# A change to a kernel

A Trainium2 kernel in raw Bass. Each change is traced through the code before it is run; then its result is given, and at the end why.

## The inputs

From the reference program:

~~~python
D_MODEL = 1024
BATCH = 1
SEQ = 256
DEPTH = 1
CHUNK = 64
D_POOL = D_MODEL // 2
POOL_WINDOWS = (2, 4, 8, 16)
POOL_GROUPS = len(POOL_WINDOWS)
POOL_GROUP_DIM = D_POOL // POOL_GROUPS
D_CONV = D_MODEL // 2
CONV_WIDTH = 3
D_IN = D_POOL + 3 * D_CONV + 2 * D_MODEL
N_KEYS = 128
N_EXPERTS = N_KEYS * N_KEYS
PEER_HEADS = 8
PEER_QUERY_DIM = 256
PEER_HALF = PEER_QUERY_DIM // 2
PEER_TOPK = 16
PEER_TOKEN_BLOCK = 128
RMS_EPS = 1e-6
DEPTH_2 = 2
N_A_LAYERS = DEPTH_2 // 2
N_B_LAYERS = DEPTH_2 - N_A_LAYERS
MEM_LEN = 256
MEM_HEADS = 4
MEM_HEAD_DIM = 64
MEM_W = MEM_HEADS * MEM_HEAD_DIM
MIX_W = D_MODEL
MAIN_W = MIX_W - MEM_W
GLA_HEADS = 4
GLA_DV = MAIN_W // GLA_HEADS
GLA_DK = GLA_DV // 2
GLA_RANK = 16
GLA_GATE_NORM = 16.0
GLA_CHUNK = 16
NSA_HEADS = 12
NSA_GROUPS = 4
NSA_HEAD_DIM = MAIN_W // NSA_HEADS
NSA_REP = NSA_HEADS // NSA_GROUPS
CMP_BLOCK = 32
CMP_STRIDE = 16
CMP_HIDDEN = 128
SEL_BLOCK = 64
SEL_TOPK = 16
WINDOW = 512
Q_BLOCK = 64
REL_BUCKETS = 32
def setup_inputs(seed=0):
    out = dict(first_inputs(seed))
    for name, value in second_inputs(seed + 1).items():
        if name != "x":
            out[name + "_2"] = value
    return out
def setup_inputs(seed=0):
    import zlib
    import numpy as np
    out = dict(_drawn_inputs(seed))
    spreads = {}
    factors = {'pool_scale': 3.101,
     'norm_mix_2': 5.157,
     'norm_mem_2': 8.0,
     'norm_ffn_2': 4.96,
     'conv_b_2': 8.0,
     'gla_b_gate_2': 8.0,
     'gla_out_norm_2': 8.0,
     'kv_norm_2': 8.0,
     'cmp_pos_2': 20.031,
     'cmp_b1_2': 200.0,
     'cmp_b2_2': 200.0,
     'final_norm_2': 22.917,
     'rel_bias_2': 3.903}
    for name, (base, spread) in spreads.items():
        noise = np.random.default_rng([zlib.crc32(name.encode()), seed]).standard_normal(out[name].shape)
        drawn = base * np.exp(spread * noise) if base else spread * noise
        out[name] = jnp.asarray(drawn.astype(out[name].dtype))
    for name, factor in factors.items():
        out[name] = (out[name] * factor).astype(out[name].dtype)
    return out
~~~

## The kernel

This version passes the check below. Parts that the changes do not touch are left out, as marked.

~~~python
import concourse.bass as bass
from concourse import mybir
from contextlib import ExitStack
S = 256
D = 1024
KT = D // 128
TT = S // 128
HEADS, TOPK, NKEYS = 8, 16, 128
UNITS = TT * HEADS
NBUF = 8
DEEP = 4
PAIRS = TOPK // 2
RING = 4
SLOT = 24 * 128
FT = 2816 // 128
PLAIN = 3
SEVEN = FT - PLAIN
GH, DK, DV = 4, 96, 192
LEVELS = 9
# ... lines 20 to 27 stand in the diff
SLOT0 = {}
_n = 0
for _name, _c, _w in STREAM:
# ... lines 31 to 38 stand in the diff
          ("gla_p2", 2, DVE_), ("gla_v1", 1, ACT_), ("gla_p3", 2, DVE_), ("gla_p4", 2, DVE_), ("gla_v2", 1, ACT_), ("gla_p5", 2, DVE_),
          ("gla_p6", 2, DVE_), ("gla_v3", 1, ACT_), ("gla_p7", 2, DVE_), ("gla_p8", 1, DVE_), ("gla_g0", 1, ACT_), ("gla_g1", 1, ACT_),
          ("gla_ms", 2, DVE_), ("gla_g2", 1, ACT_), ("gla_g3", 1, ACT_), ("wout0", 4, DVE_),
          ("mean_f0", 1, DVE_), ("ffn0", PLAIN, DVE_), ("mean_kv", 1, DVE_), ("kvc", 2, ACT_), ("nsamq", 1, ACT_), ("nsagl", 1, ACT_),
          ("cmp_hid", 1, ACT_), ("nsaq0", 1, ACT_), ("cmp_out", 1, DVE_), ("nsaq1", 1, ACT_), ("nsaq2", 1, ACT_),
          ("kvs0", 1, ACT_), ("cmp_s", 1, DVE_), ("kvs1", 1, ACT_), ("kvs2", 1, ACT_), ("cmp_pT", 1, ACT_), ("kvs3", 1, ACT_),
          ("wout1", 4, DVE_), ("mean_f1", 1, DVE_), ("ffn1", PLAIN, DVE_), ("mean_out", 1, DVE_)]
GROUP0, TAKER, TAKEN = {}, [], []
for _name, _c, _e in GROUPS:
    GROUP0[_name] = len(TAKER)
    for _ in range(_c):
        TAKER.append(_e)
        TAKEN.append(TAKER.count(_e))
USED = []
for _name, _c, _w in STREAM:
# ... lines 54 to 60 stand in the diff
        elif _name == "mix":
            USED.append(("group", GROUP0["mix"] + 2 * _s + 2))
        elif _name in ("glalr", "glamq"):
            USED.append(("group", GROUP0["gla_" + _name[3:]] + 1))
        elif _name == "glaqk":
            USED.append(("group", GROUP0["gla_qk1"] + _s if _s else GROUP0["gla_qk0"] + 1))
# ... lines 67 to 75 left out
for _name, _w in [("g_ffn", 8), ("g_final", 8), ("norm_mix", 16), ("norm_mem", 16), ("norm_ffn", 16),
                  ("kv_norm", 8), ("final_norm", 8), ("pool_scale", 4), ("conv_w", 12), ("ffn_w", 264), ("ffn_b", 88),
                  ("b_gate", 4), ("out_norm", 2), ("cmp_b1", 2), ("cmp_b2k", 1), ("cmp_b2v", 64), ("group_w", 512),
                  ("cmp_w2k", 128), ("cmp_w2v", 64), ("w_gate_up", 384), ("rel", 12)]:
# ... lines 80 to 84 left out
for _name, _w in [("ident", 128), ("mean_d", 128), ("mean_dv", 128), ("iota", 16), ("seen", 2), ("g_mix", 8), ("flips", 6 * NC), ("own", 6)]:
# ... lines 86 to 90 left out
        self.eng, self.sem, self.n, self.at = eng, sem, 0, None
# ... lines 92 to 103 left out
def program(nc, a, out):
# ... lines 105 to 108 left out
    with ctx:
        def sb(name, shape, dt=f32):
            return ctx.enter_context(nc.sbuf_tensor(name, shape, dt))
        def sem(name):
            return ctx.enter_context(nc.semaphore(name))
        wring = sb("wring", [128, RING, SLOT])
        xT = sb("xT", [128, KT, S])
        hT = sb("hT", [128, KT, S])
# ... lines 117 to 122 left out
        rstd = sb("rstd", [128, S])
# ... lines 124 to 144 left out
        def C(name, w, rows=128):
            return cst[0:rows, CST[name]:CST[name] + w]
        def P(name, i=0, w=1, rows=128):
            return prm[0:rows, PRM[name] + i:PRM[name] + i + w]
        ident = C("ident", 128)
        phase()
        sq = take(KT, S)
        memT = take(KT, S)
# ... lines 153 to 158 left out
        zc = take(12, S)
        cu = take(4, 2 + S)
        cy = take(4, S)
        convT = take(4, S)
        zg = take(16, S)
# ... lines 164 to 170 stand in the diff
        G = take(NBUF, 2 * D)
        diag = take(4, 2, 128)
        wk = take(2, 128)
# ... lines 174 to 186 left out
        gsum = take(DEEP)
        ginv = take(DEEP)
        gate = take(DEEP, 16)
# ... lines 190 to 195 stand in the diff
        sq_both, sq_fin = memn
        phase()
        sqC = take(KT, S)
# ... lines 199 to 212 left out
        pairs = take(3, GH, 128)
# ... lines 214 to 243 left out
        kvc = take(4, S)
# ... lines 245 to 262 left out
        mm, ms, mr = take(2, 2), take(2, 2), take(2, 2)
# ... lines 264 to 276 left out
        bank = [ctx.enter_context(nc.psum_tensor(f"bank{b}", [128, 512], f32)) for b in range(4)]
        wide = ctx.enter_context(nc.psum_tensor("wide", [128, 4, 512], f32))
        x_in = [sem("x_in0"), sem("x_in1")]
        prm_in = sem("prm_in")
        loaded = sem("loaded")
        more_in = sem("more_in")
        ends_in = sem("ring_ends_in")
        late = sem("late")
        w_full = [sem(f"w_full{r}") for r in range(RING)]
        d_full = [sem(f"d_full{r}") for r in range(RING)]
        group_full = sem("group_full")
        freed = {ACT_: sem("freed_by_act"), DVE_: sem("freed_by_dve")}
        zeroed = sem("zeroed")
        fence = {e: sem(f"fence_{e}") for e in ("pool", "dve")}
        squared = sem("squared")
        rooted = sem("rooted")
        normed = sem("normed")
        gained, folded, scaled = sem("gained"), sem("squares_folded"), sem("scaled_by_rstd")
        sact, sdve = sem("act_steps"), sem("dve_steps")
        pool_done, conv_done = sem("pool_done"), sem("conv_done")
# ... lines 297 to 302 stand in the diff
        peer_out = sem("peer_out")
        v_low, low_out, turned_back = sem("v_low_half"), sem("low_half_out"), sem("turned_back")
        gained0, scaled0, sq_done, fin_done = sem("gained_mix0"), sem("scaled_mix0"), sem("squares_both"), sem("squares_fin")
        onehot_in, bias_dram = sem("onehot_in"), sem("bias_dram")
        g_l, g_cs, g_dif, g_exp, g_qk, g_done, g_sq, g_out = [sem(n) for n in (
            "gate_logs", "gate_sums", "gla_to_middle", "gla_decay", "gla_decayed", "gla_summed", "gla_squared", "gla_out")]
        a_s, a_m, a_e, a_p, a_t, a_c, a_o, a_done = [sem(n) for n in (
            "att_scores", "att_max", "att_exp", "att_probs", "att_turned", "att_probsT", "att_sum", "att_out")]
        f_lin, f_conv, f_silu, f_hid, f_down, f_sum = [sem(n) for n in (
            "ffn_lin", "ffn_conv", "ffn_silu", "ffn_hidden", "ffn_down", "ffn_summed")]
        c_moved, c_b, c_v, c_e, c_x, c_p = [sem(n) for n in (
            "cmp_windows_moved", "cmp_hidden_bias", "cmp_values", "cmp_shifted", "cmp_exp", "cmp_probs")]
        n_s, n_m, n_e, n_p, n_t, n_c, n_o, n_done = [sem(n) for n in (
            "nsa_scores", "nsa_max", "nsa_exp", "nsa_probs", "nsa_turned", "nsa_probsT", "nsa_sum", "nsa_out")]
        w_sums, h_sums, prod, kept, joined = [sem(n) for n in (
            "weight_sums", "hidden_sums", "products", "products_kept", "products_joined")]
        stored = sem("stored")
# ... lines 320 to 322 left out
        NSA = [(m, base, tt) for m in range(6) for base in range(2) for tt in range(TT)]
        LATE = 16 * 11
        def nsa_head(m, base):
            return (2 * (m // 3) + base) * 3 + m % 3
# ... lines 327 to 333 stand in the diff
            for h in range(2):
                sp.dma_start(xT[:, 4 * h:4 * h + 4, :], a["xT"][:, 4 * h:4 * h + 4, :]).then_inc(x_in[h], 16)
                if h == 0:
                    sp.dma_start(cst[:], a["cst"]).then_inc(loaded, 16)
            for name, slots, width in STREAM:
                n0 = SLOT0[name]
                def load(slot, s, more=0):
                    if name == "glalr":
                        sp.wait_ge(dots, TOPK * UNITS - 28)
                    elif name == "glaqk" and slot == 1:
                        sp.wait_ge(dots, TOPK * UNITS - 2)
                    if n0 + s >= RING:
                        kind, count = USED[n0 + s - RING]
                        sp.wait_ge(group_full if kind == "group" else prod, more + count)
                    sp.dma_start(wring[:, (n0 + s) % RING, 0:width], a[name][slot]).then_inc(w_full[(n0 + s) % RING], 16)
                if name in ("ffn0", "ffn1"):
                    layer = int(name == "ffn1")
                    def load_up(s):
                        kind, count = USED[n0 + s - RING]
                        sp.wait_ge(group_full if kind == "group" else prod, count)
                        r = (n0 + s) % RING
                        sp.dma_start(wring[:, r, 0:2048], a[name][s][:, 0:2048]).then_inc(w_full[r], 16)
                    def load_down(s):
# ... lines 357 to 360 left out
                        else:
                            sp.wait_ge(group_full, USED[n0 + s - RING][1])
                        r = (n0 + s) % RING
                        sp.dma_start(wring[:, r, 2048:SLOT], a[name][s][:, 2048:SLOT]).then_inc(d_full[r], 16)
# ... lines 365 to 374 left out
                for s in range(RING if rounds else 0):
                    load(s, s)
                    if name == "win" and s == 1:
                        sp.dma_start(prm[:], a["prm"]).then_inc(prm_in, 16)
                if name == "win":
                    sp.dma_start(memT, a["memT"]).then_inc(more_in, 16)
                    sp.dma_start(invcnt, a["invcnt"]).then_inc(more_in, 16)
# ... lines 382 to 388 stand in the diff
                    with sp.Fori(0, rounds - 1) as i:
                        for s in range(2 * RING, 3 * RING):
                            load(i * RING + s, s, i * RING)
                for s in range(RING * (rounds + 1) if rounds else 0, slots):
                    load(s, s)
            for n in range(4):
                sp.wait_ge(normed, 8 * 10 + 2 * n + 2)
                sp.dma_start(out[:, 2 * n:2 * n + 2, :], hT[:, 2 * n:2 * n + 2, :]).then_inc(stored, 16)
            sp.wait_ge(stored, 64)
        @block.gpsimd
        def _(pool):
# ... lines 400 to 410 left out
            def fold(sq_, before):
                for n in range(1, 4):
                    pool.wait_ge(squared, before + n + 1)
                    if n > 1:
                        pool.wait_ge(folded, fold.n)
                    nc.gpsimd.tensor_tensor(sq_[:, 0:2, :], sq_[:, 0:2, :], sq_[:, 2 * n:2 * n + 2, :], ALU.add).then_inc(folded, 1)
                    fold.n += 1
# ... lines 418 to 434 left out
            def hidden_sums(layer, norms):
                b11, b12, b21, b22 = [hT[:, 4 * kh:4 * kh + 4, 128 * t:128 * t + 128] for kh in range(2) for t in range(2)]
                t1, t2, t3, t4 = [hsum[:, q] for q in range(4)]
                pool.wait_ge(normed, norms)
# ... lines 439 to 452 left out
            fold(sq, 0)
            fold(sqm, 4)
            pool.wait_ge(freed[ACT_], TAKEN[GROUP0["bias"] + 1])
            pool.dma_start(a["rows"], tb).then_inc(bias_dram, 16)
# ... lines 457 to 464 stand in the diff
                T_ = slice(128 * t, 128 * t + 128)
                pool.wait_ge(added, adds)
                pool.wait_ge(gained0, gains)
                nc.gpsimd.tensor_tensor(sq_fin[:, :, T_], xT[:, :, T_], xT[:, :, T_], ALU.mult).then_inc(fin_done, 1)
# ... lines 469 to 474 left out
            pool.wait_ge(normed, 40)
# ... lines 476 to 504 left out
        def _(act):
            steps = Steps(act, sact)
            def copy(o, i, scale=1.0, func=ACT.Copy, bias=None):
                kw = {"bias": bias} if bias is not None else {}
                return nc.scalar.activation(o, i, func, scale=scale, **kw)
            def full(stage, i=0):
                act.wait_ge(group_full, GROUP0[stage] + i + 1)
                return bank[(GROUP0[stage] + i) % 4]
            def halves(b, rows=128):
                return b[0:rows, :].rearrange("p (a t) -> p a t", a=2)
            def square(o, i, wait, at):
                for n in range(4):
                    act.wait_ge(wait, at[n])
                    copy(o[:, 2 * n:2 * n + 2, :], i[:, 2 * n:2 * n + 2, :], func=ACT.Square).then_inc(squared, 1)
            def root(stage, i=0, rows=128, n=S):
                b = full(stage, i)[0:rows, 0:n]
                copy(b, b, func=ACT.Sqrt, bias=eps[0:rows]).then_inc(rooted, 1)
# ... lines 522 to 528 left out
            for i in range(8):
# ... lines 530 to 541 left out
                copy(dst, halves(b)).then_inc(freed[ACT_], 1)
            with act.Fori(0, 2) as i:
                for s in range(4):
                    act.wait_ge(group_full, i * 4 + (GROUP0["win"] + s + 5))
# ... lines 546 to 550 left out
                    .then_inc(freed[ACT_], 1)
            for i in range(2):
                b = full("poolmap", i)
                for j in range(2):
# ... lines 555 to 572 stand in the diff
            def both(t, k):
# ... lines 574 to 591 stand in the diff
                        steps.join()
                    for k in (2 * p, 2 * p + 1):
                        ins = both(0, k)
# ... lines 595 to 610 stand in the diff
                    n = u * PAIRS + p
                    if n == UNITS * PAIRS - 1:
                        for e in range(2):
                            act.wait_ge(dots, 2 * n + 1 + e)
# ... lines 615 to 627 left out
                    if u == HEADS and p == 0:
                        act.wait_ge(v_used, HEADS * TOPK)
# ... lines 630 to 640 left out
            def expo(J):
# ... lines 642 to 644 left out
                for j in range(2):
                    src = wide[:, J % 2, j * S:(j + 1) * S]
# ... lines 647 to 873 left out
        def _(dve):
            steps = Steps(dve, sdve)
            V = nc.vector
            def full(stage, i=0):
                dve.wait_ge(group_full, GROUP0[stage] + i + 1)
                return bank[(GROUP0[stage] + i) % 4]
            def halves(b, rows=128):
                return b[0:rows, :].rearrange("p (a t) -> p a t", a=2)
            def norm(stage, src, outs):
# ... lines 883 to 895 left out
            def inverse(stage):
                b = full(stage)
                norm.n += 1
                dve.wait_ge(rooted, norm.n)
                V.reciprocal(rstd[:], b[:, 0:S]).then_inc(freed[DVE_], 1)
                dve.wait_ge(freed[DVE_], TAKEN[GROUP0[stage]])
# ... lines 902 to 904 left out
            def finish(dst, src, col):
                for k in range(KT):
                    V.scalar_tensor_tensor(out=dst[:, k, :], in0=src[:, k, :], scalar=col[:, k:k + 1], in1=rstd[:],
                                           op0=ALU.mult, op1=ALU.mult).then_inc(normed, 1)
# ... lines 909 to 928 left out
            src = zp[0]
            for g in range(4):
# ... lines 931 to 936 left out
                src = dst
# ... lines 938 to 949 left out
            V.tensor_tensor(convT, cy, zc[:, 4:8, :], ALU.mult).then_inc(conv_done, 1)
            dve.wait_ge(freed[ACT_], TAKEN[GROUP0["poolmap"] + 1])
            dve.wait_ge(conv_done, 1)
            for m in range(KT):
# ... lines 954 to 956 left out
                V.tensor_tensor(mixtmp[:, m % 2], halves(b), zg.rearrange("p (g k) t -> p g k t", g=2)[:, :, m, :],
                                ALU.mult).then_inc(freed[DVE_], 1)
                dve.wait_ge(freed[DVE_], TAKEN[GROUP0["mix"] + m])
                V.tensor_tensor(mT[:, m, :], mixtmp[:, m % 2, 0, :], mixtmp[:, m % 2, 1, :], ALU.add).then_inc(mixed, 1)
            def add_groups(stage, dst, col):
                for i in range(4):
                    b = full(stage, i)
                    V.tensor_tensor(xT[:, 2 * i:2 * i + 2, :], halves(b), xT[:, 2 * i:2 * i + 2, :], ALU.add)\
                        .then_inc(added, 1)
                    add_groups.n += 1
                    dve.drain().then_inc(freed[DVE_], 1)
                    dve.wait_ge(added, add_groups.n)
# ... lines 969 to 979 stand in the diff
            def select(u, step):
                k = u % DEEP
                t, h = divmod(u, HEADS)
                src = [scores[:, u, p * NKEYS:(p + 1) * NKEYS] for p in range(2)]
                flat, flat_w = cand.rearrange("p a b -> p (a b)"), cw.rearrange("p a b -> p (a b)")
                oh = [onehot[:, p, :].rearrange("p (k i) -> p k i", k=16) for p in range(2)]
                if step == 0:
                    dve.wait_ge(freed[ACT_], TAKEN[score_group(t, h)])
# ... lines 988 to 1041 left out
            def weigh(u):
                k = u % DEEP
                for r in range(TOPK):
# ... lines 1045 to 1060 left out
                    if u * PAIRS + p == UNITS * PAIRS - 1:
                        dve.wait_ge(gelu, u * PAIRS + p + 1 + r % 2)
                        V.tensor_tensor(wv[:, k, r:r + 1], act2[:, p % 2, r % 2:r % 2 + 1], gate[:, k, r:r + 1], ALU.mult).then_inc(wts, 1)
                    elif r % 2:
# ... lines 1065 to 1070 stand in the diff
                        add_back(r // 2 - 2, full("peer_back", r // 2 - 2))
                    if u == HEADS and r in (9, 11):
                        gain0(r // 2 - 4)
            def keep_sum(t):
                dve.wait_ge(v_used, HEADS * TOPK * (t + 1))
                V.tensor_copy(peer_o[:, t, 512:1024], wide[:, 3, :]).then_inc(peer_out, 1)
            def add_back(n, b):
                t, k = divmod(n, 2)
                o = xT[:, 4 * k:4 * k + 4, t * 128:t * 128 + 128]
                V.tensor_tensor(o, b[:].rearrange("p (k q) -> p k q", k=4), o, ALU.add).then_inc(added, 1)
                add_groups.n += 1
                if n < 2:
                    dve.drain().then_inc(freed[DVE_], 1)
            def gain0(n):
                t, k4 = divmod(n, 2)
                dve.wait_ge(added, 5 + n)
# ... lines 1087 to 1095 stand in the diff
                    dve.wait_ge(h2_ready, 2)
                weigh(u)
            keep_sum(1)
# ... lines 1099 to 1104 left out
            V.tensor_tensor(b[0:16, 0:S], b[0:16, 0:S], rstd[0:16, :], ALU.mult).then_inc(scaled0, 1)
            finish(hT, xT, fin[:, 2, :])
            b = full("gla_qk0")
            V.tensor_tensor(halves(b, DK), halves(b, DK), rstd[0:DK, :].unsqueeze(1).broadcast_to([DK, 2, S]), ALU.mult).then_inc(scaled0, 1)
# ... lines 1109 to 1113 left out
            for n in range(2):
                V.tensor_tensor_scan(cs[n].rearrange("p h t -> p (h t)"), reset[:, n, :], xg.rearrange("p h t -> p (h t)"),
                                     0.0, ALU.mult, ALU.add).then_inc(g_cs, 1)
# ... lines 1117 to 1136 left out
            def maxi(J):
# ... lines 1138 to 1140 left out
                src = wide[:, J % 2, :].rearrange("p (a s) -> p a s", a=2)
# ... lines 1142 to 1199 left out
            add_groups("wout0", xgF, P("norm_ffn", 0, 8))
# ... lines 1201 to 1204 left out
            def ffn(stage, layer):
# ... lines 1206 to 1208 left out
                def tap(j, k, tap_, c):
# ... lines 1210 to 1216 left out
                    src = bank[(g0 + k) % 4][:, c * S:c * S + S - sh] if plain else fu[:, k % 2, c, 0:S - sh]
# ... lines 1218 to 1374 left out
            add_groups("wout1", xgF, P("norm_ffn", 8, 8))
# ... lines 1376 to 1382 left out
        def _(pe):
            MM = nc.tensor.matmul
            def begin(stage, i=0):
                g = GROUP0[stage] + i
                if g >= 4:
                    pe.wait_ge(freed[TAKER[g - 4]], TAKEN[g - 4])
                return bank[g % 4]
            def slot(name, i):
                n = SLOT0[name] + i
                pe.wait_ge(w_full[n % RING], 16 * (n // RING + 1))
                return wring[:, n % RING, :]
            def mean(stage, src, before):
                b = begin(stage)
                for k in range(KT):
                    if k % 2 == 0:
                        pe.wait_ge(squared, before + k // 2 + 1)
                    ins = MM(b[:, 0:S], C("mean_d", 128), src[:, k, :], start=k == 0, stop=k == KT - 1)
                ins.then_inc(group_full, 1)
            def raw(w, src, b, before, mean=None):
                for k in range(KT):
                    pe.wait_ge(gained, before + k + 1)
                    for m in range(2):
                        ins = MM(b[:, m * S:(m + 1) * S], w[:, (m * KT + k) * 128:(m * KT + k + 1) * 128], src[:, k, :],
                                 start=k == 0 and m == 0, stop=k == KT - 1 and m == 1)
# ... lines 1407 to 1417 stand in the diff
                for m in range(tiles):
                    for k in range(kt):
                        if norms is not None and m == 0:
                            pe.wait_ge(normed, norms + k + 1)
                        ins = MM(b[0:rows, m * S:(m + 1) * S], w[:, (m * kt + k) * width:(m * kt + k) * width + rows],
                                 src[:, k, :], start=k == 0, stop=k == kt - 1)
                return ins
            def done(ins, stage=None):
                ins.then_inc(group_full, 1)
# ... lines 1427 to 1457 left out
            pe.wait_ge(freed[ACT_], TAKEN[GROUP0["poolmap"] + 1])
            for i in range(4):
                w = slot("mix", i)
                for j in range(2):
                    m = 2 * i + j
                    b = begin("mix", m)
                    for br, src in enumerate((poolT, convT)):
                        for k in range(4):
                            o = ((j * 2 + br) * 4 + k) * 128
# ... lines 1467 to 1486 stand in the diff
                    ins = MM(b[:, m * S:(m + 1) * S], w[:, (m * KT + k) * 128:(m * KT + k + 1) * 128],
                             src[:, k, :], start=k == 0, stop=k == KT - 1)
                return ins
            def values_half(w, src, b, t):
                for k in range(KT):
# ... lines 1492 to 1517 stand in the diff
                elif u == HEADS and p in (1, 2):
                    done(back(p - 1, begin("peer_back", p - 1)))
                elif u == HEADS + 2 and p == 1:
                    mean_both(0, begin("mean_mix0"), 4)
                elif u == UNITS - 1 and p == 0:
# ... lines 1523 to 1539 left out
            def lead(stage, b, w, rows, m, t):
                for k in range(KT):
                    if t and stage == "gla_lr":
                        pe.wait_ge(gained0, 8 + k + 1)
                    ins = MM(b[0:rows, m * S + 128 * t:m * S + 128 * t + 128],
# ... lines 1545 to 1582 stand in the diff
                    if u == HEADS - 1 and p == PAIRS - 1:
                        pe.wait_ge(dots, HEADS * TOPK)
                        token_rows(1)
                    if u == HEADS and p == 0:
# ... lines 1587 to 1655 left out
            def score(J):
                layer, kind, h, tt = JOBS[J]
                _, _, _, _, _, _, mq = job_bufs(layer)
                if J - 2 >= (0 if layer == 0 else JOBS1.start):
                    pe.wait_ge(a_m, J - 1)
                    pe.wait_ge(a_e, J - 1)
                for j in range(2):
                    lo = 64 * (h % 2)
                    ins = MM(wide[:, J % 2, j * S:(j + 1) * S], mq[lo:lo + 64, h // 2, j * 128:(j + 1) * 128],
                             memk[lo:lo + 64, layer, h // 2, :], start=True, stop=True)
                ins.then_inc(a_s, 1)
# ... lines 1667 to 1737 left out
            for i in range(4):
                b = begin("wout0", i)
                w = slot("wout0", i)
                for m in range(2):
                    for n, k in enumerate((8, 9, 0, 1, 2, 3, 4, 5, 6, 7)):
# ... lines 1743 to 1745 left out
                        src = gout[:, k, :] if k < 8 else moT[:, k - 8, :]
# ... lines 1747 to 1844 left out
            for kind in range(2):
                for l in range(LH):
                    v = kvx[:, 0, 2 * kind, l:l + 1]
                    win = bass.AP(v.tensor, v.offset, [list(v.ap[0]), [4 * (S + 16), 2], [S + 16, 2], [16, 17]])
# ... lines 1849 to 1905 left out
            def wout1(n, half):
# ... lines 1907 to 1912 left out
                src = naT[:, k, :] if k < 6 else moT1[:, k - 6, :]
# ... lines 1914 to 1989 left out
def layout(i):
# ... lines 1991 to 1994 left out
    L = {}
    L["xT"] = i["x"][0].T.reshape(KT, 128, S).transpose(1, 0, 2)
    L["memT"] = i["mem_2"][0].T.reshape(KT, 128, S).transpose(1, 0, 2)
    L["win"] = pack(i["w_in"][0])
    br = np.stack([w.reshape(4, 128, KT, 128).transpose(2, 1, 0, 3) for w in (i["w_branch_pool"][0], i["w_branch_conv"][0])], 2)
# ... lines 2000 to 2007 stand in the diff
    gw = i["gla_w_in_2"][0]
    L["glaqk"] = pack(gw[:, 0:768], DK)
    L["glag"] = pack(gw[:, 1536:2304], DK)
    L["glamq"] = pack(gw[:, 2320:2576])
    L["glalr"] = moving(gw[:, 2304:2320])
# ... lines 2013 to 2075 left out
    L["invcnt"] = np.tile(np.stack([1.0 / np.minimum(t + 1, w) for w in (2, 4, 8, 16)]).astype(f)[None], (128, 1, 1))
    L["reset"] = np.tile(np.stack([np.arange(GH * S) % n != 0 for n in (16, S)]).astype(f)[None], (DK, 1, 1))
    half = lambda n: r // (1 << n)
# ... lines 2079 to 2089 left out
def kernel(**inputs):
# ... lines 2091 to 2097 left out
    a["rows"] = nc.dram_tensor("rows_dram", (12, 896), f32, kind="Internal").ap()
# ... lines 2099 to 2104 left out
~~~

## The check

Each version is built for the chip and then run in the instruction-level simulator with its race detector on. The run must end, and the outputs must be finite and agree with the reference within bounds. A version can fail by a data race, a semaphore race, a deadlock, NaN or inf, wrong values, a read of memory that it has not written, or a refusal by the build. The simulator fills memory that was never written with NaN and refuses most reads of bytes that still belong to an earlier tile.

## Change 1, to the kernel above

~~~diff
--- before.py
+++ after.py
@@ -20,8 +20,7 @@
 NC = (S - 32) // 16 + 1
 EPS = 1e-6
 ACT_, DVE_ = "act", "dve"
-STREAM = [("win", 16, 2048), ("mix", 4, 2048), ("wout", 4, 2048), ("wqa", 1, 2048), ("wqb", 1, 2048),
-          ("wqc", 1, 2048), ("wqd", 4, 2048),
+STREAM = [("win", 16, 2048), ("mix", 4, 2048), ("wout", 4, 2048), ("wq", 7, 2048),
           ("memkv", 4, 2048), ("glalr", 1, 128), ("glaqk", 4, 1536), ("glamq", 1, 2048), ("glav", 2, 3072), ("glag", 4, 1536),
           ("wout0", 4, 2560), ("ffn0", FT, 3072), ("kvc", 2, 2048), ("nsamq", 1, 2048), ("nsagl", 1, 288), ("nsaq", 3, 2048), ("kvs", 4, 2048),
           ("wout1", 4, 2048), ("ffn1", FT, 3072)]
@@ -31,8 +30,11 @@
     SLOT0[_name] = _n
     _n += _c
 GROUPS = [("mean_x", 1, DVE_), ("wina", 4, ACT_), ("mean_mem", 1, DVE_), ("win", 12, ACT_), ("bias", 2, ACT_), ("poolmap", 2, ACT_), ("mix", 8, DVE_),
-          ("wout", 4, DVE_), ("mean_ffn", 1, DVE_), ("wqa", 1, DVE_), ("scores_a", 1, ACT_),
-          ("wqb", 1, ACT_), ("scores_b", 1, ACT_), ("wqc", 2, ACT_), ("scores_c", 2, ACT_), ("wqd", 4, ACT_), ("scores_d", 4, ACT_),
+          ("wout", 4, DVE_), ("mean_ffn", 1, DVE_), ("wqa", 1, DVE_), ("scores_a", 1, ACT_), ("woutb", 3, DVE_),
+          ("wqb", 1, ACT_), ("scores_b", 1, ACT_), ("woutc", 1, DVE_), ("wqc", 1, ACT_), ("mean_ffn1", 1, DVE_), ("scores_c", 1, ACT_),
+          ("wq3", 1, ACT_), ("scores_3", 1, ACT_), ("wq4", 1, ACT_), ("wqb1", 1, ACT_), ("scores_4", 1, ACT_),
+          ("wq5", 1, ACT_), ("wqc1", 1, ACT_), ("scores_5", 1, ACT_), ("wq6", 1, ACT_), ("wqa1", 1, ACT_), ("scores_6", 1, ACT_),
+          ("wq7", 1, ACT_), ("scores_ab1", 1, ACT_), ("scores_7", 1, ACT_), ("scores_c1", 1, ACT_),
           ("memkv", 4, ACT_),
           ("peer_back", 2, DVE_), ("gla_lr", 1, ACT_), ("mean_mix0", 1, DVE_), ("gla_qk0", 1, ACT_),
           ("gla_gate", 2, ACT_), ("mean_fin", 1, DVE_), ("gla_qk1", 3, ACT_), ("gla_p0", 2, DVE_), ("gla_v0", 1, ACT_), ("gla_mq", 1, ACT_), ("gla_p1", 2, DVE_),
@@ -54,7 +56,11 @@
     for _s in range(_c):
         if _name == "win":
             USED.append(("group", GROUP0["wina"] + _s + 1 if _s < 4 else GROUP0["win"] + _s - 3))
-        elif _name in ("wqa", "wqb", "wqc", "wqd", "wout", "wout0", "wout1", "memkv", "kvc", "nsamq", "nsagl"):
+        elif _name == "wq":
+            USED.append(("group", GROUP0[("wqb1", "wqc1", "wq3", "wq4", "wq5", "wq6", "wq7")[_s]] + 1))
+        elif _name == "wout":
+            USED.append(("group", GROUP0["woutb"] + _s + 1 if _s < 3 else GROUP0["woutc"] + 1))
+        elif _name in ("wout0", "wout1", "memkv", "kvc", "nsamq", "nsagl"):
             USED.append(("group", GROUP0[_name] + _s + 1))
         elif _name in ("nsaq", "kvs"):
             USED.append(("group", GROUP0[f"{_name}{_s}"] + 1))
@@ -164,7 +170,7 @@
         mixtmp = take(2, 2, S)
         onehots = take(896, rows=33)
         tb = take(896, rows=12)
-        mT = zc[:, 0:KT, :]
+        mT = memT
         xg0 = zg[:, 0:KT, :]
         phase(4 * KT * S)
         scores = take(UNITS, 2 * NKEYS)
@@ -190,6 +196,7 @@
         dot = take(DEEP, 16)
         act2 = take(2, 2)
         wv = take(DEEP, 16)
+        T0, T1 = slice(0, 128), slice(128, 256)
         qTa = arena[:, 0:16 * S].rearrange("p (a b) -> p a b", b=S)
         peer_o = arena[:, 0:TT * D].rearrange("p (a b) -> p a b", b=D)
         xgm = arena[:, 2048:4096].rearrange("p (k t) -> p k t", t=S)
@@ -297,6 +304,7 @@
         mixed = sem("mixed")
         added = sem("added")
         h2_ready = sem("h2_ready")
+        added_t1, squared_t1, normed_t1 = sem("added_t1"), sem("squared_t1"), sem("normed_t1")
         idx_ready, fs_ready, gexp_ready = sem("idx_ready"), sem("fs_ready"), sem("gexp_ready")
         g_full = [sem(f"g_full{b}") for b in range(NBUF)]
         dots, gelu, wts, diags, v_used = sem("dots"), sem("gelu"), sem("wts"), sem("diags"), sem("v_used")
@@ -327,7 +335,7 @@
         def job_bufs(layer):
             return (attE, attP, attm, atts, attr, moT, gmq) if layer == 0 else (mE, mP, mm, ms, mr, moT1, nmq)
         def score_group(t, h):
-            return GROUP0["scores_" + "abccdddd"[h]] + (0 if h < 2 else t if h < 4 else 2 * (h // 2 - 2) + t)
+            return GROUP0["scores_" + (f"{h}" if h > 2 else "abc"[h] if t == 0 else "c1" if h == 2 else "ab1")]
         block = ctx.enter_context(nc.Block())
         @block.sync
         def _(sp):
@@ -382,7 +390,7 @@
                     for r in range(2):
                         sp.dma_start(wring[:, r, 2048:SLOT], a["keys"][:, r]).then_inc(ends_in, 16)
                     for r in range(2):
-                        sp.dma_start(wring[:, 2 + r, 2048:SLOT], a["wqt"][:, r]).then_inc(ends_in, 16)
+                        sp.dma_start(wring[:, 2 + r, 2048:SLOT], a["wqa"][:, r]).then_inc(ends_in, 16)
                 if rounds:
                     for s in range(RING, 2 * RING):
                         load(s, s)
@@ -457,8 +465,12 @@
             pool.dma_start(a["turned"],
                            tb[:, 512:896].unsqueeze(1).broadcast_to([12, 128, 384])).then_inc(bias_dram, 16)
             pool.wait_ge(bias_dram, 32)
-            fold(sq, 8)
-            pool.wait_ge(normed, 32)
+            for n in range(1, 4):
+                pool.wait_ge(squared, 9 + n)
+                if n > 1:
+                    pool.wait_ge(folded, fold.n)
+                nc.gpsimd.tensor_tensor(sq[:, 0:2, T0], sq[:, 0:2, T0], sq[:, 2 * n:2 * n + 2, T0], ALU.add).then_inc(folded, 1)
+                fold.n += 1
             for u in range(UNITS):
                 gather(u)
             def squares_fin(t, adds, gains):
@@ -555,18 +567,25 @@
                     ins = copy(poolT[:, 2 * i + j, :], b[:, j * S:(j + 1) * S], scale=P("pool_scale", 2 * i + j))
                 ins.then_inc(freed[ACT_], 1)
             act.preload_act_table(ACT.Sqrt)
-            square(sq, xT, added, [1, 2, 3, 4])
-            root("mean_ffn")
-            def queries(i, b):
-                copy(qTa[:, 2 * i:2 * i + 2, :], halves(b)).then_inc(freed[ACT_], 1)
+            for n in range(4):
+                act.wait_ge(added, n + 1)
+                copy(sq[:, 2 * n:2 * n + 2, T0], xT[:, 2 * n:2 * n + 2, T0], func=ACT.Square).then_inc(squared, 1)
+            root("mean_ffn", n=128)
+            def square_t1(n):
+                act.wait_ge(added_t1, n + 1)
+                copy(sq[:, 2 * n:2 * n + 2, T1], xT[:, 2 * n:2 * n + 2, T1], func=ACT.Square).then_inc(squared_t1, 1)
+            def queries(h, b):
+                copy(qTa[:, 2 * h:2 * h + 2, :], halves(b)).then_inc(freed[ACT_], 1)
+            def queries_half(h, t, b):
+                copy(qTa[:, 2 * h:2 * h + 2, 128 * t:128 * t + 128], b[:, 0:256].rearrange("p (a t) -> p a t", a=2))\
+                    .then_inc(freed[ACT_], 1)
+            def scores_half(u, b, n=1):
+                copy(scores[:, u:u + n, :], b[:, 0:256 * n].rearrange("p (a t) -> p a t", a=n)).then_inc(freed[ACT_], 1)
             def exps(u):
                 k = u % DEEP
                 act.wait_ge(fs_ready, u + 1)
                 nc.scalar.activation(gexp[:, k, :], fs[:, k, :], ACT.Exp, bias=negm[:, k:k + 1],
                                      accum_out=gsum[:, k:k + 1]).then_inc(gexp_ready, 1)
-            def keep_scores(stage, i, t, c):
-                u = t * HEADS + 2 * c
-                copy(scores[:, u:u + 2, :], halves(full(stage, i))).then_inc(freed[ACT_], 1)
             def memory(i):
                 dst = memv[:, i // 2] if i % 2 else memk[:, i // 2]
                 copy(dst, halves(full("memkv", i))).then_inc(freed[ACT_], 1)
@@ -574,18 +593,21 @@
                 return copy(sq_both[:, k, 128 * t:128 * t + 128], xT[:, k, 128 * t:128 * t + 128], func=ACT.Square,
                             scale=fin[:, 1, k:k + 1])
             def evict(u, p):
-                if u < 2 and p == 5:
-                    queries(5 + 2 * u, full("wqd", 1 + 2 * u))
-                elif u == 1 and p == 1:
-                    queries(6, full("wqd", 2))
-                elif (u, p) in ((1, 7), (2, 1)):
-                    c = 2 if u == 1 else 3
-                    for t in range(TT):
-                        keep_scores("scores_d", 2 * (c - 2) + t, t, c)
-                elif u in (2, 3) and p == 5:
-                    memory(2 * (u - 2))
-                elif u in (3, 4) and p == 2:
-                    memory(2 * (u - 3) + 1)
+                if u == 0 and p == 5:
+                    queries(3, full("wq3"))
+                elif 1 <= u <= 4 and p == 4:
+                    queries(u + 3, full(f"wq{u + 3}"))
+                elif 1 <= u <= 3 and p == 6:
+                    h = (1, 2, 0)[u - 1]
+                    queries_half(h, 1, full(("wqb1", "wqc1", "wqa1")[u - 1]))
+                elif u == 4 and p == 6:
+                    scores_half(HEADS, full("scores_ab1"), 2)
+                elif u <= 4 and p == 7:
+                    keep_head(f"scores_{u + 3}", u + 3)
+                elif u == 5 and p == 2:
+                    scores_half(HEADS + 2, full("scores_c1"))
+                elif (u, p) in KEPT_AT:
+                    memory(KEPT_AT.index((u, p)))
                 elif u == HEADS + 1 and p < 4:
                     if p == 0:
                         act.wait_ge(added, 6)
@@ -595,16 +617,18 @@
                     ins.then_inc(sq_done, 1)
             def keep_head(stage, h):
                 copy(scores.rearrange("p (t h) n -> p t h n", t=TT)[:, :, h, :], halves(full(stage))).then_inc(freed[ACT_], 1)
-            keep_head("scores_a", 0)
-            queries(1, full("wqb"))
-            keep_head("scores_b", 1)
+            KEPT_AT = [(5, 7), (6, 5), (7, 3), (7, 7)]
+            scores_half(0, full("scores_a"))
+            for n in range(3):
+                square_t1(n)
+            queries_half(1, 0, full("wqb"))
+            scores_half(1, full("scores_b"))
+            square_t1(3)
+            queries_half(2, 0, full("wqc"))
+            root("mean_ffn1", n=128)
+            scores_half(2, full("scores_c"))
             exps(0)
-            for i in range(2):
-                queries(2 + i, full("wqc", i))
             exps(1)
-            for t in range(TT):
-                keep_scores("scores_c", t, t, 1)
-            queries(4, full("wqd", 0))
             for u in range(UNITS):
                 k = u % DEEP
                 for p in range(PAIRS):
@@ -969,11 +993,34 @@
                     for k in range(2 * i, 2 * i + 2):
                         gain(dst, xT, col, k)
             add_groups.n = 0
-            add_groups("wout", xg0, P("g_ffn", 0, 8))
-            inverse("mean_ffn")
-            V.tensor_tensor(qTa[:, 0:2, :], halves(full("wqa")), rstd[:].unsqueeze(1).broadcast_to([128, 2, S]), ALU.mult)\
+            def halves_of(b):
+                return b[:, 0:256].rearrange("p (a t) -> p a t", a=2)
+            def inverse_half(stage, T_):
+                b = full(stage)
+                norm.n += 1
+                dve.wait_ge(rooted, norm.n)
+                V.reciprocal(rstd[:, T_], b[:, 0:128]).then_inc(freed[DVE_], 1)
+                dve.wait_ge(freed[DVE_], TAKEN[GROUP0[stage]])
+            def finish_half(T_, ks, sem_):
+                for k in ks:
+                    V.scalar_tensor_tensor(out=hT[:, k, T_], in0=xT[:, k, T_], scalar=P("g_ffn", k), in1=rstd[:, T_],
+                                           op0=ALU.mult, op1=ALU.mult).then_inc(sem_, 1)
+            for i in range(4):
+                V.tensor_tensor(xT[:, 2 * i:2 * i + 2, T0], halves_of(full("wout", i)), xT[:, 2 * i:2 * i + 2, T0], ALU.add)\
+                    .then_inc(added, 1)
+                add_groups.n += 1
+                dve.drain().then_inc(freed[DVE_], 1)
+                dve.wait_ge(added, add_groups.n)
+                for k in range(2 * i, 2 * i + 2):
+                    V.tensor_scalar(xg0[:, k, T0], xT[:, k, T0], P("g_ffn", k), None, ALU.mult).then_inc(gained, 1)
+            inverse_half("mean_ffn", T0)
+            V.tensor_tensor(qTa[:, 0:2, T0], halves_of(full("wqa")), rstd[:, T0].unsqueeze(1).broadcast_to([128, 2, 128]), ALU.mult)\
                 .then_inc(freed[DVE_], 1)
-            finish(hT, xT, P("g_ffn", 0, 8))
+            finish_half(T0, range(0, 4), normed)
+            def add_t1(n):
+                b = full("woutb", n) if n < 3 else full("woutc")
+                V.tensor_tensor(xT[:, 2 * n:2 * n + 2, T1], halves_of(b), xT[:, 2 * n:2 * n + 2, T1], ALU.add).then_inc(added_t1, 1)
+                dve.drain().then_inc(freed[DVE_], 1)
             def join():
                 steps.join()
                 dve.sem_inc(fence["dve"])
@@ -1065,6 +1112,13 @@
                         dve.wait_ge(gelu, u * PAIRS + p + 1)
                         V.tensor_tensor(wv[:, k, 2 * p:2 * p + 2], act2[:, p % 2, :], gate[:, k, 2 * p:2 * p + 2],
                                         ALU.mult).then_inc(wts, 1)
+                    if u == 0 and r == 2:
+                        inverse_half("mean_ffn1", T1)
+                    if u == 0 and r == 3:
+                        dve.wait_ge(added_t1, 4)
+                        finish_half(T1, range(0, 4), normed_t1)
+                    if u == 0 and r == 4:
+                        finish_half(T1, range(4, 8), normed_t1)
                     if u == HEADS and r == 1:
                         keep_sum(0)
                     if u == HEADS and r in (5, 7):
@@ -1087,9 +1141,16 @@
                 for k in range(4 * k4, 4 * k4 + 4):
                     V.tensor_scalar(xgm[:, k, 128 * t:128 * t + 128], xT[:, k, 128 * t:128 * t + 128], fin[:, 2, k:k + 1], None,
                                     ALU.mult).then_inc(gained0, 1)
-            for u in range(2):
-                for step in range(13):
-                    select(u, step)
+            for step in range(13):
+                select(0, step)
+            finish_half(T0, range(4, 8), normed)
+            for n in range(3):
+                add_t1(n)
+            for step in range(4):
+                select(1, step)
+            add_t1(3)
+            for step in range(4, 13):
+                select(1, step)
             dve.wait_ge(h2_ready, 1)
             for u in range(UNITS):
                 if u == HEADS:
@@ -1407,11 +1468,11 @@
                     if k == 5 and mean:
                         mean_folded(*mean)
                 return ins
-            def mean_folded(stage, src, folds):
+            def mean_folded(stage, src, folds, n=S):
                 b = begin(stage)
                 pe.wait_ge(folded, folds)
                 for k in range(2):
-                    ins = MM(b[:, 0:S], C("mean_d", 128), src[:, k, :], start=k == 0, stop=k == 1)
+                    ins = MM(b[:, 0:n], C("mean_d", 128), src[:, k, :], start=k == 0, stop=k == 1)
                 ins.then_inc(group_full, 1)
             def project(w, src, b, rows=128, tiles=2, kt=KT, width=None, norms=None):
                 width = width or rows
@@ -1467,20 +1528,29 @@
                             ins = MM(b[:, br * S:(br + 1) * S], w[:, o:o + 128], src[:, k, :], start=k == 0, stop=k == 3)
                     done(ins)
             pe.wait_ge(mixed, 8)
+            def tokens(w, src, b, t, ms=(0, 1), norms=None):
+                for m in ms:
+                    for k in range(KT):
+                        if norms and m == 0:
+                            pe.wait_ge(normed, norms + k + 1)
+                        ins = MM(b[:, m * 128:(m + 1) * 128], w[:, (m * KT + k) * 128:(m * KT + k + 1) * 128],
+                                 src[:, k, 128 * t:128 * t + 128], start=k == 0, stop=k == KT - 1)
+                return ins
             for i in range(4):
                 b = begin("wout", i)
-                done(project(slot("wout", i), mT, b))
+                done(tokens(slot("wout", i), mT, b, 0))
             def token_rows(t):
                 for k in range(KT):
                     ins = nc.tensor.transpose(wide[:, k // 4, (k % 4) * 128:(k % 4 + 1) * 128],
                                               hT[:, k, t * 128:(t + 1) * 128], ident)
                 ins.then_inc(h2_ready, 1)
-            def score(stage, i, t, c, w, w0):
-                b = begin(stage, i)
-                for j in range(4):
-                    hp = 4 * c + j
-                    ins = MM(b[:, j * 128:(j + 1) * 128], qTa[:, hp, t * 128:(t + 1) * 128],
-                             w[:, (hp - w0) * 128:(hp - w0 + 1) * 128], start=True, stop=True)
+            def score_rows(stage, pairs):
+                b = begin(stage)
+                for i, (h, t) in enumerate(pairs):
+                    for j in range(2):
+                        hp = 2 * h + j
+                        ins = MM(b[:, (2 * i + j) * 128:(2 * i + j + 1) * 128], qTa[:, hp, 128 * t:128 * t + 128],
+                                 wring[:, hp // 8, 2048 + (hp % 8) * 128:2048 + (hp % 8 + 1) * 128], start=True, stop=True)
                 done(ins)
             def half(w, src, b, m):
                 for k in range(KT):
@@ -1492,26 +1562,44 @@
                     ins = MM(b[:, t * 256:(t + 1) * 256], src[:, k, t * 128:(t + 1) * 128],
                              w[:, k * 256:(k + 1) * 256], start=k == 0, stop=k == KT - 1)
                 return ins
+            MEMORY_AT = [(5, 2), (5, 5), (6, 0), (6, 3), (6, 6), (7, 1), (7, 4), (7, 6)]
+            def tokens_of(b, m, t):
+                for k in range(KT):
+                    ins = MM(b[:, m * 128:(m + 1) * 128], wring[:, 2 + m, 2048 + k * 128:2048 + (k + 1) * 128],
+                             hT[:, k, 128 * t:128 * t + 128], start=k == 0, stop=k == KT - 1)
+                return ins
             def between(u, p):
-                if u == 0 and p % 2 or u == 1 and p in (1, 3):
-                    i, m = divmod(4 * u + p // 2, 2)
-                    b = begin("wqd", 1 + i) if m == 0 else bank[(GROUP0["wqd"] + 1 + i) % 4]
-                    ins = half(slot("wqd", 1 + i), hT, b, m)
+                if (u, p) in ((0, 2), (0, 4)) or 1 <= u <= 4 and p in (1, 3):
+                    stage, m = f"wq{u + 3}", int(p in (3, 4))
+                    if u == 0:
+                        pe.wait_ge(normed_t1, 8)
+                    b = begin(stage) if m == 0 else bank[GROUP0[stage] % 4]
+                    ins = half(slot("wq", u + 2), hT, b, m)
                     if m:
                         done(ins)
-                elif u == 1 and p in (5, 7):
-                    w = wring[:, 1, 2048:SLOT]
-                    c = 2 + p // 7
-                    pe.wait_ge(freed[ACT_], TAKEN[GROUP0["wqd"] + 2 * c - 3])
-                    for t in range(TT):
-                        score("scores_d", 2 * (c - 2) + t, t, c, w, 8)
-                elif u in (2, 3) and p % 2:
-                    l = u - 2
-                    i, m = divmod(p // 2, 2)
-                    if u == 2 and p == 1:
-                        pe.wait_ge(normed, 32)
-                    b = begin("memkv", 2 * l + i) if m == 0 else bank[(GROUP0["memkv"] + 2 * l + i) % 4]
-                    w = slot("memkv", 2 * l + i)
+                elif 1 <= u <= 2 and p == 5:
+                    stage = ("wqb1", "wqc1")[u - 1]
+                    done(tokens(slot("wq", u - 1), hT, begin(stage), 1))
+                elif u == 3 and p == 5:
+                    b = begin("wqa1")
+                    for m in range(2):
+                        ins = tokens_of(b, m, 1)
+                    done(ins)
+                elif u <= 4 and p == 6:
+                    pe.wait_ge(freed[ACT_], TAKEN[GROUP0[f"wq{u + 3}"]])
+                    score_rows(f"scores_{u + 3}", [(u + 3, 0), (u + 3, 1)])
+                elif u == 4 and p == 5:
+                    pe.wait_ge(freed[ACT_], TAKEN[GROUP0["wqa1"]])
+                    score_rows("scores_ab1", [(0, 1), (1, 1)])
+                elif u == 5 and p == 1:
+                    pe.wait_ge(freed[ACT_], TAKEN[GROUP0["wqc1"]])
+                    score_rows("scores_c1", [(2, 1)])
+                elif (u, p) in MEMORY_AT:
+                    n = MEMORY_AT.index((u, p)) // 2
+                    l, i = divmod(n, 2)
+                    m = MEMORY_AT.index((u, p)) % 2
+                    b = begin("memkv", n) if m == 0 else bank[(GROUP0["memkv"] + n) % 4]
+                    w = slot("memkv", n)
                     ins = values_half(w, memn[l], b, m) if i else half(w, memn[l], b, m)
                     if m:
                         done(ins)
@@ -1545,38 +1633,41 @@
                              w[:, (m * KT + k) * rows:(m * KT + k + 1) * rows], xgm[:, k, 128 * t:128 * t + 128],
                              start=k == 0, stop=k == KT - 1)
                 return ins
-            def score_head(stage, h, w):
-                b = begin(stage)
-                for t in range(TT):
-                    for j in range(2):
-                        hp = 2 * h + j
-                        ins = MM(b[:, (2 * t + j) * 128:(2 * t + j + 1) * 128], qTa[:, hp, t * 128:(t + 1) * 128],
-                                 w[:, hp * 128:(hp + 1) * 128], start=True, stop=True)
-                done(ins)
-            w = slot("wqa", 0)
-            done(raw(w, xg0, begin("wqa"), 8, ("mean_ffn", sq, 9)))
             pe.wait_ge(ends_in, 64)
-            w = wring[:, 0, 2048:SLOT]
+            b = begin("wqa")
+            for k in range(KT):
+                pe.wait_ge(gained, 8 + k + 1)
+                for m in range(2):
+                    ins = MM(b[:, m * 128:(m + 1) * 128], wring[:, 2 + m, 2048 + k * 128:2048 + (k + 1) * 128], xg0[:, k, T0],
+                             start=k == 0 and m == 0, stop=k == KT - 1 and m == 1)
+                if k == 5:
+                    mean_folded("mean_ffn", sq[:, :, T0], 9, 128)
+            done(ins)
+            b = begin("woutb", 0)
+            tokens(slot("wout", 0), mT, b, 1, (0,))
             pe.wait_ge(freed[DVE_], TAKEN[GROUP0["wqa"]])
-            score_head("scores_a", 0, w)
+            score_rows("scores_a", [(0, 0)])
+            done(tokens(slot("wout", 0), mT, b, 1, (1,)))
+            for i in (1, 2):
+                b = begin("woutb", i)
+                done(tokens(slot("wout", i), mT, b, 1))
             b = begin("wqb")
-            done(project(slot("wqb", 0), hT, b, norms=24))
+            done(tokens(slot("wq", 0), hT, b, 0, norms=24))
+            b = begin("woutc")
+            tokens(slot("wout", 3), mT, b, 1, (0,))
+            pe.wait_ge(freed[ACT_], TAKEN[GROUP0["wqb"]])
+            score_rows("scores_b", [(1, 0)])
+            done(tokens(slot("wout", 3), mT, b, 1, (1,)))
             token_rows(0)
-            pe.wait_ge(freed[ACT_], TAKEN[GROUP0["wqb"]])
-            score_head("scores_b", 1, w)
-            b = begin("wqc", 0)
-            done(project(slot("wqc", 0), hT, b))
-            b = begin("wqc", 1)
-            for m in range(2):
-                for k in range(KT):
-                    ins = MM(b[:, m * S:(m + 1) * S], wring[:, 2 + m, 2048 + k * 128:2048 + (k + 1) * 128], hT[:, k, :],
-                             start=k == 0, stop=k == KT - 1)
+            b = begin("wqc")
+            done(tokens(slot("wq", 1), hT, b, 0))
+            b = begin("mean_ffn1")
+            for k in range(KT):
+                pe.wait_ge(squared_t1, k // 2 + 1)
+                ins = MM(b[:, 0:128], C("mean_d", 128), sq[:, k, T1], start=k == 0, stop=k == KT - 1)
             done(ins)
-            pe.wait_ge(freed[ACT_], TAKEN[GROUP0["wqc"] + 1])
-            for t in range(TT):
-                score("scores_c", t, t, 1, w, 0)
-            b = begin("wqd")
-            done(project(slot("wqd", 0), hT, b))
+            pe.wait_ge(freed[ACT_], TAKEN[GROUP0["wqc"]])
+            score_rows("scores_c", [(2, 0)])
             for u in range(UNITS):
                 for p in range(PAIRS):
                     n = u * PAIRS + p
@@ -2000,8 +2091,7 @@
     L["mix"] = br.reshape(4, 2, 128, 1024).transpose(0, 2, 1, 3).reshape(4, 128, 2048)
     L["wout"] = pack(i["w_out"][0])
     wq = pack(i["w_q"][0])
-    L["wqa"], L["wqb"], L["wqc"], L["wqd"] = wq[0:1], wq[1:2], wq[2:3], wq[4:8]
-    L["wqt"] = wq[3].reshape(128, 2, 1024)
+    L["wqa"], L["wq"] = wq[0].reshape(128, 2, 1024), wq[1:8]
     L["keys"] = i["sub_keys"][0].transpose(3, 0, 1, 2).reshape(128, 2, 1024)
     mk = i["w_mem_kv_2"]
     L["memkv"] = cat([x for l in range(2) for x in (pack(mk[l][:, 0:256]), moving(mk[l][:, 256:512]))])
~~~

### Trace

1. Hunks in order.
- STREAM: `wqa`..`wqd` become `("wq", 7, 2048)`; wring slots 24 to 30.
- GROUPS: 34 to 60 re-cut; banks by index mod 4.
- USED: release points for `wq` and `wout`.
- `mT = memT`; `T0`, `T1`; semaphores `added_t1`, `squared_t1`, `normed_t1`.
- `score_group`; SP loads `wqa` instead of `wqt` into the ends of wring 2 and 3.
- Pool: inline T0 fold, `normed` wait dropped.
- ACT: T0 squares, `square_t1`, half evictions, new `evict`, new prologue.
- DVE: T0 `wout`, `inverse_half`, `finish_half`, `add_t1`, insertions in `weigh`, split select(1).
- PE: `tokens`, `score_rows`, new `between`, new prologue.
- `layout`: `wqa` and `wq`.

2. Group numbers. poolmap is 20-21, mix 22-29, wout 30-33, mean_ffn 34, wqa 35, scores_a 36, woutb 37-39, wqb 40, scores_b 41, woutc 42, wqc 43, mean_ffn1 44, scores_c 45, wq3 46, scores_3 47, wq4 48, wqb1 49, scores_4 50, wq5 51, wqc1 52, scores_5 53, wq6 54, wqa1 55, scores_6 56, wq7 57, scores_ab1 58, scores_7 59, scores_c1 60, memkv 61-64. Does PE's `group_full` order match? In the prologue `mean_folded` fires inside wqa at k == 5 (35th), then wqa, scores_a, woutb0 (begun before scores_a but done after), woutb1, woutb2, wqb, scores_b, woutc, wqc, mean_ffn1, scores_c. It matches.

3. In the loop: u=0 does wq3 at p 2,4 and scores_3 at 6. u=1 does wq4 at 1,3, wqb1 at 5, scores_4 at 6; u=2 likewise with wq5, wqc1, scores_5. u=3 has wq6, wqa1, scores_6. u=4 has wq7, scores_ab1 at 5 (that arm is reached, since earlier p == 5 arms stop at u=3), scores_7 at 6. u=5 p=1 does scores_c1. memkv finishes at (5,5), (6,3), (7,1), (7,6). Ascending throughout.

4. ACT's frees must follow the same order for `TAKEN`. Prologue: scores_a, wqb, scores_b, wqc, scores_c. Loop: wq3 (0,5), scores_3 (0,7), wq4 (1,4), wqb1 (1,6), scores_4 (1,7), ..., wq7 (4,4), scores_ab1 (4,6), scores_7 (4,7), scores_c1 (5,2), memkv at (5,7), (6,5), (7,3), (7,7). DVE frees mean_ffn, wqa, woutb0-2, woutc, mean_ffn1 in that order. Matches.

5. Can the prologue lock up? PE's wqb waits `normed` 32; DVE gives 25-28 before select(0) and 29-32 after it. select(0) needs scores_a, which PE did earlier and ACT copies first. DVE then runs `add_t1(0..2)` on woutb, which PE finished before wqb. ACT's `square_t1(0..2)` proceed, then wqb, then scores_b. PE's scores_b begin (41) needs woutb0 freed, and woutc (42) needs woutb1 freed: both by `add_t1`. select(1) step 0 needs scores_b freed; `add_t1(3)` needs woutc, which PE issues without waiting for DVE again. `square_t1(3)` follows and mean_ffn1 gets its four counts. No cycle in printed lines.

6. `exps(0)` now stands after `scores_half(2)`, hence behind `add_t1(3)`, hence behind all of select(0) and four steps of select(1). Would a hidden step of select(0) wait on `gexp_ready`? The bodies (lines 988-1041) are left out, so this cannot be settled; the printed lines show only `fs_ready` leading to `exps`.

7. Loop waits: PE at (0,2) waits `normed_t1` 8. DVE gives these at r = 3 and r = 4 of weigh(0), after `inverse_half("mean_ffn1", T1)` at r = 2, whose `rooted` count ACT posts before the loop. DVE at r = 4 needs gelu of early pairs only, and `diag` holds four pairs, so PE stalled at pair 2 does not hold ACT there. scores_3 at (0,6) waits the copy at (0,5); select(3) reads it from weigh(1), the same distance at which old scores kept at (1,7) fed unit 4.

8. `rooted`: ffn T0 is 3 and T1 is 4; `norm.n` counts both. `squared` still ends at 12 and the fold's waits 10, 11, 12 equal the old `before + n + 1`; `folded` reaches 9, PE's number. `added` ends at 4, so `gain0`'s `5 + n` holds; `normed` ends at 32 as before, with T1 on its own semaphore.

9. Overlays. `sq` is arena columns 0-2047, memT 2048-4095, `qTa` 0-4095. Does `qTa[:, 0:2, T0]` overwrite live squares? mean_ffn was read before `rooted` released DVE. T1 squares lie in the other half of each 256-column row; heads' T1 parts and full head 3 are written only after groups 46 and up, later on PE than mean_ffn1. Pool's reads of `sq` T0 precede `folded` 9, hence wqb. Closed.

10. mT in memT: `qTa` heads 4-7 cover it. `queries(4)` follows wq4 (48), and the last read of mT is woutc (42) on PE, whose matmuls complete in program order by the Trainium skill's TensorE page. The old content was read by ACT's squares, ordered through `squared`, fold, mean_mem and `rooted`, and presumably by DVE's memory norm (lines left out), earlier on DVE, which waits for its own later `conv_done` before it writes mT. `G` starting at 12288 no longer meets mT, which the old zc place would have done while T1 of wout was pending.

11. Gathers: does losing `normed` 32 let `G` overwrite xg0? Indices come from select(0), which stands on DVE after wqa was full, so PE has read xg0. The wait inside `gather` is left out, but it must cover its indices.

12. Ring. wq slot s holds head s+1: `slot("wq", u + 2)` is head u+3; slots 0 and 1 serve both wqb/wqb1 and wqc/wqc1. Slot 28 reuses 24 and waits wqb1 (u=1), needed at u=2; slot 29 waits wqc1 (u=2), needed at u=3; slot 30 waits wq3; memkv 31 waits wq4. Load order on SP never waits on a group needing a later load. wout slots wait woutb/woutc, the second reads. memkv keeps index 31, so later ring places are unchanged. Ends at columns 2048-3071 hold keys and wqa; widths up to glav stay within 2048, and glav loads come after the peer loop's near end (`glaqk` waits `dots`). Closed.

13. Layout: `wq[0].reshape(128, 2, 1024)` puts tile m at ring 2+m, read at `2048 + k * 128`: agrees. Keys index `hp // 8`, `hp % 8`: agrees. scores_ab1 gives units 8 and 9 in columns 0-255 and 256-511; `scores_half(HEADS, ..., 2)` fits.

14. PSUM flags: `tokens` starts each m at k == 0 after the prior m ended; wqa starts only at m == 0, k == 0, so m == 1 finds cleared bits and overwrites, as the PSUM page of the Trainium skill describes. Each bank's re-begin waits the free four groups earlier.

15. memkv moved to u 5-7: memn is overwritten by `both` from u=9 on ACT, after `memory` at (7,7); Pool's sq_fin waits `gained0`, behind peer_back, after memkv on PE. `token_rows(1)` reads hT T1 after PE's `normed_t1` 8.

16. Forecast: no printed fault. The riskiest new access is mT over memT beneath `qTa`, closed by `full(f"wq{u + 3}")` before `queries`. The open point is step 6; a hang there would be the leading alternative. The version is expected to pass.

Verdict before the run: it passes the check (chance of passing: 77 in 100).

### Result

The version passed the check. It also gave the right result on a Trainium2 chip.

## Why change 1 passed

A near version deadlocked:

~~~text
DeadlockException: Deadlock detected!
simulate(): machine quiescent with 42 timeline(s) still parked — deadlock:
  core 0 I-1160: parked on SemWait { wait: SyncWait { sync_type: semaphore, id: 152, ant_name: Some("v_used"), wait_mode: sem_ge_imm, wait_value: Some(137), wait_reg: None }, receive_overhead_ns: 8 }
  core 0 I-156: parked on SemWait { wait: SyncWait { sync_type: semaphore, id: 148, ant_name: Some("dots"), wait_mode: sem_ge_imm, wait_value: Some(228), wait_reg: None }, receive_overhead_ns: 0 }
[cut]
~~~

From that version to this one:

~~~diff
--- before.py
+++ after.py
@@ -607,6 +607,6 @@
                 elif u == 5 and p == 2:
                     scores_half(HEADS + 2, full("scores_c1"))
-                elif (u, p) in ((5, 7), (6, 5), (7, 5), (9, 5)):
-                    memory((5, 6, 7, 9).index(u))
+                elif (u, p) in KEPT_AT:
+                    memory(KEPT_AT.index((u, p)))
                 elif u == HEADS + 1 and p < 4:
                     if p == 0:
@@ -618,4 +618,5 @@
             def keep_head(stage, h):
                 copy(scores.rearrange("p (t h) n -> p t h n", t=TT)[:, :, h, :], halves(full(stage))).then_inc(freed[ACT_], 1)
+            KEPT_AT = [(5, 7), (6, 5), (7, 3), (7, 7)]
             scores_half(0, full("scores_a"))
             for n in range(3):
@@ -1562,5 +1563,5 @@
                              w[:, k * 256:(k + 1) * 256], start=k == 0, stop=k == KT - 1)
                 return ins
-            MEMORY_AT = [(5, 3), (5, 5), (6, 1), (6, 3), (7, 1), (7, 3), (9, 1), (9, 3)]
+            MEMORY_AT = [(5, 2), (5, 5), (6, 0), (6, 3), (6, 6), (7, 1), (7, 4), (7, 6)]
             def tokens_of(b, m, t):
                 for k in range(KT):
~~~

The place that could break is the shared count `group_full`: `full` waits for `GROUP0[stage] + i + 1`, so the tensor engine must finish groups in `GROUPS` order. memkv is groups 61-64 and peer_back 65-66. `MEMORY_AT` ends at (7, 6), before `peer_back` is issued at u == HEADS, p 1 and 2. `KEPT_AT` evicts each group after it is finished, the last at (7, 7). This rule comes from the code.

In the near version the fourth memkv group stood at (9, 1) and (9, 3). After (8, 2) the count was then 66, not 67. At unit 8, r == 7, `add_back(1, ...)` waits through `full("peer_back", 1)` for 67. That count could come only at (9, 3). The tensor engine needs unit 8's weights from the blocked vector engine to get there, so the two close a cycle.

The message fits. `v_used` 137 is 128 + 9, inside unit 8; its waiter is not named, likely a consumer held behind the stall. `dots` 228 is `TOPK * UNITS - 28`, the sync queue's `glalr` wait, a victim. Earlier, r == 5 would have passed only on the second peer_back's count (not run apart).

The trace in hindsight. The forecast was right. Step 3 decided it: it lists the memkv finishes at (5,5), (6,3), (7,1), (7,6), all before u = 8, and finds the order ascending. It stops at memkv and does not set the last finish against peer_back at (8, 1); step 15 only remarks that peer_back comes "after memkv on PE". The near version broke exactly there, while the last step ranked mT under `qTa` as riskiest.

Steps 6, 10 and 11 rested partly on left-out lines (the bodies of `select`, the memory norm and where zc lies, the wait in `gather`). The run settles step 6's doubt: delaying `exps(0)` causes no hang.

To carry over. When groups are moved in a schedule whose consumers wait on one running count, check that the producer finishes them in the listed order, up to the first neighbouring group that did not move. A group finished late leaves a later group's consumer one count short, and it hangs if the late group depends on that consumer.
